# A change to a kernel

A Trainium2 kernel in Tile. Each change is traced through the code before it is run; then its result is given, and at the end why.

## The inputs

From the reference program:

~~~python
D_MODEL = 1024
BATCH = 1
SEQ = 1024
DEPTH = 1
HEAD_DIM = 64
HEADS_PER_GROUP = 4
DILATED_GROUPS = ((128, 1), (512, 4), (2048, 16))
N_GROUPS = len(DILATED_GROUPS)
N_ATTN_HEADS = N_GROUPS * HEADS_PER_GROUP
ATTN_WIDTH = N_ATTN_HEADS * HEAD_DIM
ATTN_OUT_WIDTH = HEADS_PER_GROUP * HEAD_DIM
ROT_DIM = HEAD_DIM // 4
ROPE_THETA = 500000.0
BLOCK = 128
POOL_WINDOWS = (2, 4, 8, 16)
POOL_GROUP_WIDTH = 128
POOL_WIDTH = len(POOL_WINDOWS) * POOL_GROUP_WIDTH
N_BRANCHES = 2
IN_WIDTH = 3 * ATTN_WIDTH + POOL_WIDTH + N_BRANCHES * D_MODEL
D_FF = 2816
RMS_EPS = 1e-6
kernel_name = "hybrid_dilated_attn_pool_macaron_block"
_drawn_inputs = setup_inputs
def setup_inputs(seed: int = 0) -> dict:
    key = jax.random.key(seed)
    ks = jax.random.split(key, 20)
    f32 = jnp.float32
    def nrm(k, shape, fan_in):
        return jax.random.normal(k, shape, f32) * (fan_in ** -0.5)
    def gain(k, shape):
        return 1.0 + 0.02 * jax.random.normal(k, shape, f32)
    L = DEPTH
    return {
        "x": jax.random.normal(ks[0], (BATCH, SEQ, D_MODEL), f32),
        "ffn1_norm": gain(ks[1], (L, D_MODEL)),
        "ffn1_w1": nrm(ks[2], (L, D_MODEL, D_FF), D_MODEL),
        "ffn1_w3": nrm(ks[3], (L, D_MODEL, D_FF), D_MODEL),
        "ffn1_w2": nrm(ks[4], (L, D_FF, D_MODEL), D_FF),
        "mix_norm": gain(ks[5], (L, D_MODEL)),
        "w_in": nrm(ks[6], (L, D_MODEL, IN_WIDTH), D_MODEL),
        "w_branch_attn": nrm(ks[7], (L, ATTN_OUT_WIDTH, D_MODEL), ATTN_OUT_WIDTH),
        "w_branch_pool": nrm(ks[8], (L, POOL_WIDTH, D_MODEL), POOL_WIDTH),
        "pool_w": nrm(ks[9], (L, len(POOL_WINDOWS), POOL_GROUP_WIDTH, POOL_GROUP_WIDTH), POOL_GROUP_WIDTH),
        "pool_scale": gain(ks[10], (L, POOL_WIDTH)),
        "w_out": nrm(ks[11], (L, D_MODEL, D_MODEL), D_MODEL),
        "ffn2_norm": gain(ks[12], (L, D_MODEL)),
        "ffn2_w1": nrm(ks[13], (L, D_MODEL, D_FF), D_MODEL),
        "ffn2_w3": nrm(ks[14], (L, D_MODEL, D_FF), D_MODEL),
        "ffn2_w2": nrm(ks[15], (L, D_FF, D_MODEL), D_FF),
        "final_norm": gain(ks[16], (D_MODEL,)),
    }
def setup_inputs(seed=0):
    import zlib
    import numpy as np
    out = dict(_drawn_inputs(seed))
    spreads = {}
    factors = {'ffn1_norm': 6.117,
     'mix_norm': 5.766,
     'pool_scale': 17.093,
     'ffn2_norm': 24.269,
     'final_norm': 8.19}
    for name, (base, spread) in spreads.items():
        noise = np.random.default_rng([zlib.crc32(name.encode()), seed]).standard_normal(out[name].shape)
        drawn = base * np.exp(spread * noise) if base else spread * noise
        out[name] = __import__('jax').numpy.asarray(drawn.astype(out[name].dtype))
    for name, factor in factors.items():
        out[name] = (out[name] * factor).astype(out[name].dtype)
    return out
~~~

## The kernel

This version passes the check below. Parts that the changes do not touch are left out, as marked.

~~~python
import math
from contextlib import ExitStack
import numpy as np
import concourse.bass as bass
import concourse.tile as tile
from concourse import mybir
from concourse._compat import with_exitstack
F32 = mybir.dt.float32
F32R = mybir.dt.float32r
AF = mybir.ActivationFunctionType
OP = mybir.AluOpType
AX = mybir.AxisListType
P = 128
S = 1024
D = 1024
NT = S // P
KT = D // P
DFF = 2816
NFT = DFF // P
EPS = 1e-6
HALF = 512
HD = 64
SC = HD ** -0.5
GROUPS = 3
# ... lines 25 to 27 left out
RAW_BUFS = 7
TMP_BUFS = 3
# ... lines 30 to 37 left out
    def __init__(self, nc, pool):
        self.nc, self.pool = nc, pool
        self.pieces, self.tiles = [], {}
        self.depth = self.n_loaded = self.n_used = self.n_back = self.end = 0
        self.apart, self.n_apart, self.places = set(), 0, 0
    def room(self):
        if self.n_loaded in self.apart:
            return self.n_apart < self.places
        return self.n_loaded - self.n_apart < self.n_back + self.depth
    def load(self):
        while self.n_loaded < self.end and self.room():
            j = self.n_loaded
            self.n_apart += j in self.apart
            src, shape, *place = self.pieces[j]
            t = self.pool.tile([P, 1024], F32, tag="raw", bufs=RAW_BUFS, name=f"raw{j}") if not place else place[0](f"raw{j}")
            n = math.prod(shape)
            v = t[:, :n]
            if len(shape) == 2:
                v = v.rearrange("p (a c) -> p a c", a=shape[0])
            if len(shape) == 3:
                a = v.rearrange("p (a k c) -> p a k c", a=shape[0], k=shape[1])
                for k in range(shape[1]):
                    self.nc.sync.dma_start(a[:, :, k], src[:, :, k])
            else:
                self.nc.sync.dma_start(v, src)
            self.tiles[j] = v
            self.n_loaded += 1
    def get(self):
        j = self.n_used
        self.n_used += 1
        return self.tiles.pop(j)
# ... lines 69 to 72 left out
NPAIR = NFT // 2
PAIRS = [slice(j, min(j + 2, NPAIR)) for j in range(0, NPAIR, 2)]
APART = (13, 14, 22, 23, 37, 38)
class Product:
    def __init__(self, left, right, loads, drops, to):
        self.left, self.right, self.loads, self.drops, self.to = left, right, loads, drops, to
# ... lines 79 to 94 left out
def three(hi_lo_l, hi_lo_r):
    lh, ll = hi_lo_l
    rh, rl = hi_lo_r
    return ((lh, rh), (lh, rl), (ll, rh))
# ... lines 99 to 127 left out
):
    nc = tc.nc
    ve, ac, gp, pe = nc.vector, nc.scalar, nc.gpsimd, nc.tensor
    def sbuf(name, side="left", bufs=1):
        return tc.tile_pool(name=name, bufs=bufs, side=side, reuse_waits="tile")
    consts = ctx.enter_context(sbuf("consts"))
    keep = ctx.enter_context(sbuf("keep", "right"))
    small = ctx.enter_context(sbuf("small", bufs=4))
    psum = ctx.enter_context(tc.tile_pool(name="psum", bufs=4, space=bass.MemoryType.PSUM))
    dram = ctx.enter_context(tc.tile_pool(name="dram", bufs=1, space=bass.MemoryType.DRAM))
    def bank(tag, name):
        return psum.tile([P, HALF], F32, tag=tag, name=name)
    def tmp(name):
        return keep.tile([P, 1024], F32, tag="tmp", bufs=TMP_BUFS, name=name)
    def row(name):
        return keep.tile([P, 1024], F32, tag="raw", bufs=RAW_BUFS, name=name)
    def h_tile(name):
        return keep.tile([P, D], F32, tag="h", bufs=NT, name=name)
    consts.tile([P, 24], F32, name="pad")
    ident = consts.tile([P, P], F32, name="ident")
    ones = consts.tile([P, P], F32, name="ones")
    mhalf = consts.tile([P, 1], F32, name="mhalf")
    consts.tile([P, 32], F32, name="pad2")
# ... lines 151 to 154 left out
    def load_gain(src, name):
        t = keep.tile([P, D], F32, tag="gain", bufs=1, name=f"gain_{name}")
        nc.scalar.dma_start(t, src.to_broadcast([P, D]))
        return t
    raws = Stream(nc, keep)
    downs = []
    def ffn_pieces(w1, w3, w2, ahead):
        order = [(j, w, i) for j in range(NPAIR) for w in (w1, w3) for i in range(2)]
        order.sort(key=lambda o: (o[2], o[0]) if o[0] < ahead else (2,))
        spare = lambda j, i: (h_tile,) if ahead == 3 and (j, i) == (0, 1) else ()
        raws.pieces += [(w[2 * j + i], (1024,), *spare(j, i)) for j, w, i in order]
        by = w2.rearrange("(j o p) c -> o p j c", o=2, p=P)
# ... lines 167 to 173 left out
    def mix_blocks(kind, n, hp):
        def qkv(hp, j):
            by = w_qkv[hp * GROUPS + n].rearrange("j p (k c) -> p j k c", k=2)
# ... lines 177 to 188 left out
    LATE = [([(pool_w, (512,))], None, 512)] + [([(w_ab[d], (768,))], None, 768) for d in range(KT)]
# ... lines 190 to 198 left out
    raws.pieces += [b[0] for b in blocks_of[:AHEAD]]
    for q, b in enumerate(blocks_of):
        raws.pieces += b[1:] if q < AHEAD else b
        if 0 < q <= len(LATE):
            raws.pieces += LATE[q - 1][0]
    raws.end = len(raws.pieces)
    ffn_pieces(w1b, w3b, w2b, 2)
    inv = {}
    def squares(t, out):
        inv[t] = small.tile([P, 2], F32, tag="nst", name=f"nst_{t}")
        ac.activation(out, h[t], AF.Square, accum_out=inv[t][:, 0:1])
    def inverse(t):
        st = inv[t]
        ve.tensor_scalar(st[:, 0:1], st[:, 0:1], 1.0 / D, EPS, op0=OP.mult, op1=OP.add)
# ... lines 213 to 220 stand in the diff
        inverse(t)
        scaled(t, y, gain)
        return y
    SUMS = ("t4", "b22", "b11", "t2", "b21", "t3", "t1")
    LOWS, HIGHS = slice(0, HALF), slice(HALF, S)
    def sums_of_x(pool, name, order, **kw):
        return {
            s: tuple(pool.tile([P, 4, HALF], F32R, name=f"x{part}_{s}_{name}", **kw) for part in ("hi", "lo"))
            for s in order
        }
    class Sevens:
        def __init__(self, name, X, fw, fs=None):
# ... lines 233 to 239 stand in the diff
            w = self.fw.tile([P, 2, HALF], F32R, tag="wc", bufs=4, name=f"wc_{self.name}{n}")
            ac.activation(w[:, 0], src, AF.Copy)
            self.n_lo += 1
            eng = eng or (ve if self.n_lo % 3 == 0 else gp)
            eng.tensor_tensor(w[:, 1], src, w[:, 0].bitcast(F32), op=OP.subtract)
            return w
        def product(self, p, w, x, start=True):
            hi, lo = self.X[x]
            order = [(k, q) for q in self.terms for k in range(4)]
            for n, (k, q) in enumerate(order):
                r = slice(k * P, (k + 1) * P)
                a, b = three((w[:, 0, r], w[:, 1, r]), (hi[:, k, :], lo[:, k, :]))[q]
                pe.matmul(p, a, b, start=(start and n == 0), stop=(n == 11), skip_group_check=not start)
    ORDER = (1, 6, 2, 7, 5, 4, 3)
    class Quad:
        def __init__(self, sv, n):
            self.sv, self.n = sv, n
            self.a = []
            self.bank, self.w, self.src = {}, {}, {}
            self.s1 = None
        def get(self):
            r = raws.get()
            self.a += [r[:, :HALF], r[:, HALF:]]
        def operand(self, m, eng=None):
            if m in self.w:
                return
            self.summed(m)
            self.w[m] = self.sv.split(self.src.pop(m), f"{self.n}{m}", eng)
        def summed(self, m, whole=True, eng=ve):
# ... lines 269 to 274 left out
            n, half_tile = self.n, self.sv.half_tile
# ... lines 276 to 299 left out
        def run(self, m, back=True):
            if m not in self.w:
                self.operand(m)
            w, n = self.w.pop(m), self.n
            x = {1: "b11", 2: "b21", 3: "b22", 4: "t4", 5: "t1", 6: "t2", 7: "t3"}[m]
            key = {1: "x", 2: "x", 5: "v", 3: "v"}.get(m, m)
            first = key not in self.bank
            if first:
                self.bank[key] = bank("mm" if key in ("x", "v") else "acc", f"u_{self.sv.name}{n}{m}")
            self.sv.product(self.bank[key], w, x, start=first)
            if m == 3 and back:
                raws.back(2)
            return self.bank[key]
    class Rows:
        def __init__(self, X, what, src, t, tag="acc", p=None, eng=ac):
            q = t % 4
            self.hi, self.lo = (v[:, :, q * P:(q + 1) * P] for v in X[what])
            p = self.flat = bank(tag, f"x_{what}_{t}") if p is None else p
            self.p = p.rearrange("p (k q) -> p k q", k=4)
            for k in range(4):
                pe.transpose(self.p[:, k, :], src[:, k * P:(k + 1) * P], ident)
            if eng is ac:
                ac.activation(self.hi, self.p, AF.Copy)
            else:
                eng.tensor_copy(self.hi, self.p)
        def lower(self):
            ve.tensor_tensor(self.lo, self.p, self.hi.bitcast(F32), op=OP.subtract)
        def keep(self, dst):
            ac.activation(dst.rearrange("p (k q) -> p k q", k=4), self.p, AF.Copy)
    class Parts:
        def __init__(self, X, what, src, t, now=True):
            q = t % 4
            self.hi, self.lo = (v[:, :, q * P:(q + 1) * P] for v in X[what])
            self.src = src.rearrange("p (k q) -> p k q", k=4)
            if now:
                self.higher()
        def higher(self):
            ac.activation(self.hi, self.src, AF.Copy)
        def lower(self, eng=ve):
            eng.tensor_tensor(self.lo, self.src, self.hi.bitcast(F32), op=OP.subtract)
    class Entry:
        def __init__(self, sv, todo, low, more):
            self.sv, self.todo, self.low, self.more = sv, todo, low, more
            self.banks = {}
        def operand(self, i):
            if i < len(self.todo):
                self.todo[i][0].operand(self.todo[i][1], gp)
        def out(self, i):
            self.todo[i][2](self.todo[i][1], self.banks.pop(i))
        def product(self, i):
            self.banks[i] = self.todo[i][0].run(self.todo[i][1])
        def run(self, high, after, first=0):
# ... lines 352 to 379 left out
            for t in range(4, NT - 1):
# ... lines 381 to 387 left out
                t1 = first_less(p12, t)
                t2 = bank("acc", f"x_t2_{t}")
# ... lines 390 to 418 left out
            t1 = first_less(p12, t)
            before, t2 = t2, bank("acc", f"x_t2_{t}")
# ... lines 421 to 424 left out
            r2.lower()
            r3 = Parts(X, "t3", p12, t)
            self.product(k)
            self.more(1)
            r3.lower()
            r1 = Parts(X, "t1", t1, t)
            r1.lower(gp)
            take_fourth(before, t - 1)
            self.more(2)
            self.out(k)
            take_fourth(t2, t)
            for n in (6, 7, 5):
                r4[n].higher()
                r4[n].lower(gp if n == 5 else ve)
            self.more(3)
# ... lines 440 to 465 stand in the diff
            self.b_out(m, self.B.run(m))
        def a_out(self, m, p):
            lows, highs = slice(0, HALF), slice(HALF, S)
            u2 = self.place(0, highs)
            if m == 1:
                ac.activation(u2, p, AF.Copy)
            elif m == 6:
# ... lines 473 to 480 stand in the diff
                ve.tensor_tensor(self.place(1, lows), p, u2, op=OP.add)
# ... lines 482 to 495 stand in the diff
            if m == 1:
                u[2] = self.u2(f"{j}2")
                ac.activation(u[2], p, AF.Copy)
            elif m == 6:
# ... lines 500 to 513 stand in the diff
                ve.tensor_tensor(c, p, u[3], op=OP.add)
                d = self.place(1, highs)
                ve.tensor_tensor(d, d, c, op=OP.mult)
            elif m == 4:
                ve.scalar_tensor_tensor(u[3], p, -1.0, u[3], op0=OP.mult, op1=OP.add)
                d = self.place(1, lows)
                ve.tensor_tensor(d, d, u[3], op=OP.mult)
            else:
                ve.tensor_tensor(u[2], p, u[2], op=OP.add)
                d = self.place(0, highs)
                ve.tensor_tensor(d, d, u[2], op=OP.mult)
        def finish(self, place=None):
            for _ in self.parts(place):
                pass
        def parts(self, place=None, apart=False):
            j, y = self.j, self.y
            lows, highs = slice(0, HALF), slice(HALF, S)
# ... lines 531 to 541 left out
            sums = ((6, a12, a12, a22, OP.subtract), (5, a21, a21, a11, OP.subtract), (0, e, a11, a22, OP.add))
# ... lines 543 to 549 left out
    def up(sv, sums, between, name, room, begun):
        with tc.manual_schedule():
# ... lines 552 to 554 left out
            then = Pair(sv, len(begun), sums)
            ahead = [(w, m) for _, w, m, _ in items] + [(then.A, m) for m in ORDER[:2]]
            parts, res = [], []
            for k, (q, w, m, out) in enumerate(items):
                p, _, before, out = items[k - 1]
# ... lines 560 to 563 left out
                if m == last:
                    raws.depth = 6 if q is not begun[-1] else 4
                if k > 0:
# ... lines 567 to 569 left out
                        next(g, None)
                    if p is not q:
                        parts.append(p.parts(apart=True))
            out = items[-1][3]
            out(last, res[-1])
            for g in parts:
                for _ in g:
                    pass
# ... lines 578 to 600 stand in the diff
        with tc.manual_schedule():
            items = [(w, m, out) for w, out in ((end.A, end.a_out), (end.B, end.b_out)) for m in ORDER]
            n = len(items)
            res = []
            for k, (w, m, out) in enumerate(items):
                if k + 2 < n:
                    items[k + 2][0].operand(items[k + 2][1])
                if k == 7:
                    d.load(0, tmp)
                    d.load(1, row)
# ... lines 611 to 623 left out
            end.b_out(ORDER[-1], res[-1])
        return d
    def spilled(name):
        return [
            [dram.tile([P, js.stop - js.start, HALF], F32, name=f"gs_{name}{m}_{js.start}") for js in PAIRS]
            for m in range(7)
        ]
    class Down:
        def __init__(self, name, sums, half_tile, pair):
            self.name, self.sums, self.half_tile = name, sums, half_tile
            self.parts = pair.parts(self.place)
            self.steps = [(m, s) for m in range(len(DOWN)) for s in range(len(PAIRS))]
            self.held, self.g, self.ops, self.banks = {}, {}, {}, {}
# ... lines 637 to 642 stand in the diff
            js = PAIRS[self.steps[i][1]]
            return js.stop - js.start
        def place(self, name):
            return self.dp.tile([P, 1024], F32, tag="sum", bufs=1, name=name)
        def spare_g(self, name):
            return self.dp.tile([P, 1024], F32, tag="g", bufs=2, name=name)
        def load(self, i, alloc=None):
            alloc = alloc or (tmp if i > 3 else self.spare_g)
            m, s = self.steps[i]
            g = alloc(f"g_{self.name}{i}").rearrange("p (a c) -> p a c", a=2)[:, :self.size(i)]
            nc.sync.dma_start(g, self.sums[DOWN[m].left][s])
            self.g[i] = g
        def split(self, side, srcs, n):
            hi, lo = (
# ... lines 657 to 660 left out
            eng = gp if self.n_lo % 4 == 0 and 1 < n < self.last_shared else ve
# ... lines 662 to 700 left out
        def multiply(self, i, t):
            m, s = self.steps[i]
            if m not in self.banks:
                self.banks[m] = [bank(("mm", "acc")[m % 2], f"d_{self.name}{m}_{q}") for q in range(4)]
            (a, w), size = self.ops[i], self.size(i)
            ts = slice(t * P, (t + 1) * P)
            for j in range(size):
                first, last = s == 0 and j == 0, s == len(PAIRS) - 1 and j == size - 1
                for q, (l, r) in enumerate(three(tuple(v[:, j, ts] for v in a), tuple(v[:, j, :] for v in w))):
                    pe.matmul(self.banks[m][t], l, r, start=(first and q == 0), stop=(last and q == 2))
# ... lines 711 to 717 stand in the diff
            self.half_tile = half_tile
            n = len(self.steps)
            done = []
            for i, (m, s) in enumerate(self.steps):
                if i < n - 2:
                    for t in range(4):
                        self.multiply(i, t)
                if i == n - 1:
                    for t in range(4):
# ... lines 727 to 729 left out
                        after(m, t)
                ahead = tick is None and m == len(DOWN) - 1 and i + 2 < n
# ... lines 732 to 745 left out
                if i == len(PAIRS) + 2:
                    raws.places = 2
                    raws.load()
# ... lines 749 to 752 left out
                if tick is not None:
                    tick(i)
    gain1 = consts.tile([P, KT], F32, name="gain1")
    warm = consts.tile([P, 1], F32, name="warm")
    cnt = consts.tile([P, 4, 16], F32, name="cnt")
    psc = consts.tile([P, 4], F32, name="psc")
    nc.scalar.dma_start(gain1, ffn1_norm)
    nc.scalar.dma_start(ident, c_ident)
# ... lines 761 to 979 stand in the diff
    X_mix = {}
    def down_room(name):
        return dstack.enter_context(sbuf(f"down_{name}"))
    def room1():
        scope.close()
        X_mix.update(sums_of_x(xstack.enter_context(sbuf("xa")), "mix", ("b21", "b11")))
        return down_room("f1")
    def load_residual():
# ... lines 988 to 994 stand in the diff
    gains_of = []
    with sbuf("up1", "right") as fp:
        sv1 = Sevens("f1", X, fp)
# ... lines 998 to 1003 stand in the diff
    v_dram = [dram.tile([P, 2, S], F32, name=f"v{u}") for u in range(HPAIRS * GROUPS)]
    pool_dram = [dram.tile([P, 2, S], F32, name=f"pool{g}") for g in range(4)]
    gate_dram = [dram.tile([P, 2, S], F32, name=f"gate{d}") for d in range(KT)]
    def by_tiles(g, v, half):
        if g == 1:
            return v.rearrange("p (r b j) -> p b r j", r=4, b=2)[:, half]
        if g == 2:
            return v.rearrange("p (c n) -> p c n", c=8)[:, :, half * HD:(half + 1) * HD]
        return v[:, half * HALF:(half + 1) * HALF]
# ... lines 1013 to 1018 left out
    class Mix:
        def __init__(self, sv, q):
            self.kind, self.g, self.hp = MIX[q]
            self.q = q
            self.quad = Quad(sv, f"m{q}")
            self.order = self.g if self.kind in ("qk", "v") else 0
            self.y, self.then = [], None
        def place(self, row_, half):
            while len(self.y) <= row_:
                n = f"y_m{self.q}_{len(self.y)}"
                early = self.q < 2 and not self.y
                self.y.append(fm.tile([P, S], F32, tag="y", bufs=2, name=n) if early else h_tile(n))
            return by_tiles(self.order, self.y[row_], half)
        def out(self, m, p):
# ... lines 1033 to 1036 left out
            elif m == 6:
                u2 = self.place(0, 1)
# ... lines 1039 to 1151 left out
        pool_w_in.append(fm.tile([P, 2, HALF], F32R, tag="y", bufs=2, name="pool_w"))
# ... lines 1153 to 1155 left out
        tables[g] = keep.tile([P, 4, 2, P], F32, tag="gain", bufs=1, name=f"table{g}_in")
# ... lines 1157 to 1161 left out
        pieces, op, n = LATE[i]
# ... lines 1163 to 1167 left out
            hi = keep.tile([P, 1024], F32R, tag="tmp", bufs=TMP_BUFS, name=f"late_hi{i}")[:, :n]
# ... lines 1169 to 1173 left out
        lo = w.bitcast(F32R)
# ... lines 1175 to 1180 left out
        for part, v in enumerate((hi, lo)):
# ... lines 1182 to 1191 left out
        hi, lo, y = ring[u][n // 2]
# ... lines 1193 to 1202 left out
        return keep.tile([P, S], F32R, tag="h", bufs=NT, name=name)
    def row_part(name):
        return keep.tile([P, S], F32R, tag="raw", bufs=RAW_BUFS, name=name)
# ... lines 1206 to 1208 left out
        for part, v in enumerate(v_of[u]):
# ... lines 1210 to 1227 left out
    def mix_operand(k, part=0):
# ... lines 1229 to 1236 left out
    entry = Entry(svm, [(q.quad, m, q.out) for j in (0, 2) for m in (1, 2) for q in mixes[j:j + 2]], h[:4],
                  mix_operand)
# ... lines 1239 to 1241 left out
            return pool.tile([P, D], F32, tag="row", bufs=3, name=n)
# ... lines 1243 to 1342 left out
                mask = keep.tile([P, 384], F32, tag="gain", bufs=1, name="mask")
# ... lines 1344 to 1397 left out
        w, src = w_o_tile(i), w_o_in.pop(i)
# ... lines 1399 to 1415 left out
        def place(dt, name):
            t = places.pop(0)
            return t if dt is F32R else t.bitcast(F32)
# ... lines 1419 to 1427 left out
        by = d.rearrange("(b p r) c -> b p r c", b=2, r=4)
# ... lines 1429 to 1445 left out
        eng.tensor_tensor(w, top.to_broadcast(every), m, op=OP.subtract)
# ... lines 1447 to 1449 left out
        eng.tensor_tensor(f, w, l, op=OP.mult)
# ... lines 1451 to 1453 left out
        eng.tensor_tensor(f, w, top.to_broadcast(every), op=OP.mult)
# ... lines 1455 to 1475 left out
        banks = [bank("mm", f"s{q}_{a}") for a in range(2)]
# ... lines 1477 to 1520 left out
        tiles, n = pair(q)
        banks = [bank("acc", f"tp{q}_{j}") for j in range(-(-n // HALF))]
# ... lines 1523 to 1532 left out
        tiles, n = pair(q)
        hi = a2.tile([P, 2 * HALF], F32R, tag="ehi", name=f"ehi{q}")
        lo = a2.tile([P, 2 * HALF], F32R, tag="elo", name=f"elo{q}")
# ... lines 1536 to 1560 left out
    own, outs = {}, {}
# ... lines 1562 to 1588 left out
        hi, lo = (v[:, c] for v in att_parts[hp])
        ac.activation(hi, o[2], AF.Copy)
        lower.tensor_tensor(lo, o[2], hi.bitcast(F32), op=OP.subtract)
# ... lines 1592 to 1596 left out
        cols = slice(half * HALF, (half + 1) * HALF)
# ... lines 1598 to 1643 left out
        cols = slice(half * HALF, (half + 1) * HALF)
# ... lines 1645 to 1650 left out
        cols = slice(half * HALF, (half + 1) * HALF)
# ... lines 1652 to 1668 left out
        for _ in range(n):
# ... lines 1670 to 1684 left out
    first = first_w_o()
# ... lines 1686 to 1780 left out
    sums = spilled("f2")
# ... lines 1782 to 1784 left out
    pairs = [Pair(sv2, j, sums, True) for j in range(2)]
# ... lines 1786 to 1792 left out
    ops, banks = {}, {}
# ... lines 1794 to 1806 left out
        return tuple(op.tile([P, 2, HALF], F32R, tag=f"a{part}", bufs=3, name=f"o_{part}{i}") for part in ("hi", "lo"))
# ... lines 1808 to 1811 left out
        hi, lo = ops[i]
        ve.tensor_tensor(lo, lefts.pop(i), hi.bitcast(F32), op=OP.subtract)
# ... lines 1814 to 1827 left out
        w, ts = w_o_parts[i], slice(t * P, (t + 1) * P)
# ... lines 1829 to 1832 left out
        for (th, n), sign in DOWN[m].to:
# ... lines 1834 to 1838 left out
    def step_o(i, ts=range(4)):
# ... lines 1840 to 1850 left out
    def lower(t, rs):
        for r in rs:
            r.lower()
        for r, c in zip(rs, (LOWS, HIGHS)):
            r.keep(h[t][:, c])
# ... lines 1856 to 1915 left out
        raws.end = len(raws.pieces)
        raws.depth = 4
# ... lines 1918 to 1950 left out
        raws.depth = 5
# ... lines 1952 to 1965 left out
    raws.depth = 6
# ... lines 1967 to 1972 left out
    down = up(sv2, sums, load_residual2, "f2", room2, pairs)
    fs.close()
    raws.depth = RAW_BUFS
    final_gain = gains_of[1]
    def own_row(n):
        return pool.tile([P, D], F32, tag="row", bufs=2, name=n)
# ... lines 1979 to 1998 left out
        rows = slice(t * P, (t + 1) * P)
# ... lines 2000 to 2007 left out
        rows = slice(t * P, (t + 1) * P)
# ... lines 2009 to 2035 left out
    ident = np.eye(P, dtype=f)
# ... lines 2037 to 2042 left out
    inv = (f(500000.0) ** (-np.arange(0, 16, 2, dtype=f) / f(16))).astype(f)
# ... lines 2044 to 2093 left out
def kernel(**inputs):
# ... lines 2095 to 2099 left out
    for name in _ORDER:
        v = np.ascontiguousarray(given[name])
        arrays[f"in_{name}_dram"] = v
        args.append(nc.dram_tensor(f"in_{name}_dram", v.shape, mybir.dt.from_np(v.dtype), kind="ExternalInput").ap())
    args.append(nc.dram_tensor("out_0_dram", (S, D), F32, kind="ExternalOutput").ap())
# ... lines 2105 to 2108 left out
~~~

## The check

Each version is built for the chip and then run in the instruction-level simulator with its race detector on. The run must end, and the outputs must be finite and agree with the reference within bounds. A version can fail by a data race, a semaphore race, a deadlock, NaN or inf, wrong values, a read of memory that it has not written, or a refusal by the build. The simulator fills memory that was never written with NaN and refuses most reads of bytes that still belong to an earlier tile. Tile gives a tile its slot at its first write; tiles of one tag take their slots in the order in which the code first writes them, while other ready work may be reordered; a deadlock over slots is found when the kernel is built. The race detector takes semaphore waits and drains, with what follows from them, as order. Queue order serves between TensorE's matmuls and transposes, except in the row-tile case below; on another engine it does not order a compute instruction's write after an earlier compute instruction's read, whatever the distance. It also counts as data races, when nothing orders them, two engines on one PSUM bank and 32-partition quadrant, reads included; two matmuls from different row tiles of one tiling mode into one bank and quadrant; and two Pool instructions in which different Q7 cores both read or both write the same 16 partitions, the cores being counted from each operand's start partition. A wait on an engine's compute instruction covers its earlier compute instructions. Most reads of SBUF or PSUM bytes last written under another tensor's name are refused, padding included.

## Change 1, to the kernel above

~~~diff
--- before.py
+++ after.py
@@ -213,8 +213,6 @@
         gp.tensor_tensor(st[:, 1:2], st[:, 0:1], mhalf, op=OP.pow)
     def scaled(t, out, gain):
         ve.scalar_tensor_tensor(out, h[t], inv.pop(t)[:, 1:2], gain, op0=OP.mult, op1=OP.mult)
-    def scaled_part(t, c, gain):
-        ve.scalar_tensor_tensor(h[t][:, c], h[t][:, c], inv[t][:, 1:2], gain[:, c], op0=OP.mult, op1=OP.mult)
     def norm_rows(t, gain, name, alloc=row):
         y = alloc(f"hn_{name}{t}")
         squares(t, y)
@@ -233,7 +231,7 @@
             self.name, self.X, self.fw, self.fs = name, X, fw, fs or fw
             self.n_lo = 0
             self.terms = (0, 1, 2)
-            self.led = {}
+            self.norm = None
         def half_tile(self, tag, n):
             return self.fs.tile([P, HALF], F32, tag=tag, bufs=4, name=f"{tag}_{self.name}{n}")
         def split(self, src, n, eng=None):
@@ -440,26 +438,17 @@
             s.lower()
             after(t)
     class Pair:
-        def __init__(self, sv, j, sums, early=False, spare=False):
+        def __init__(self, sv, j, sums, early=False, u2=None):
             self.sv, self.j, self.sums = sv, j, sums
-            self.place_of = [h_tile if spare else tmp, h_tile if early else tmp]
-            self.u2 = (lambda n: h_tile(f"u2_{n}")[:, :HALF]) if spare else (lambda n: sv.half_tile("u", n))
+            self.place_of = [tmp, h_tile if early else tmp]
+            self.u2 = u2 or (lambda n: sv.half_tile("u", n))
             self.y = []
             self.A, self.B = Quad(sv, f"{j}a"), Quad(sv, f"{j}b")
             self.u = {}
-            self.led = sv.led.get(j)
-            self.order = ORDER if self.led is None else (2, *(m for m in ORDER if m not in (1, 2)))
         def place(self, row, cols):
             while len(self.y) <= row:
                 self.y.append(self.place_of[len(self.y)](f"y_{self.sv.name}{self.j}_{len(self.y)}"))
             return self.y[row][:, cols]
-        def fetch_a(self):
-            if self.led is not None:
-                nc.sync.dma_start(self.place(0, slice(HALF, S)), self.led[0])
-        def fetch_b(self):
-            if self.led is not None:
-                self.u[2] = self.u2(f"{self.j}2")
-                nc.sync.dma_start(self.u[2], self.led[1])
         def a(self, m):
             self.a_out(m, self.A.run(m))
         def b(self, m):
@@ -473,8 +462,8 @@
                 ve.tensor_tensor(u2, p, u2, op=OP.add)
             elif m == 2:
                 c = self.place(0, lows)
-                if self.led is not None:
-                    ve.tensor_tensor(c, p, u2, op=OP.add)
+                if self.sv.norm is not None:
+                    ve.tensor_tensor(c, p, self.sv.norm[:, lows], op=OP.mult)
                     p = c
                 ac.activation(c, p, AF.Silu)
             elif m == 7:
@@ -482,14 +471,18 @@
             elif m == 5:
                 c22 = self.place(1, highs)
                 ve.tensor_tensor(c22, p, self.place(1, lows), op=OP.add)
-                ac.activation(c22, c22, AF.Silu)
+                self.lit(c22, highs)
             elif m == 4:
                 u3 = self.place(1, lows)
                 ve.scalar_tensor_tensor(u3, p, -1.0, u3, op0=OP.mult, op1=OP.add)
-                ac.activation(u3, u3, AF.Silu)
+                self.lit(u3, lows)
             else:
                 ve.tensor_tensor(u2, p, u2, op=OP.add)
-                ac.activation(u2, u2, AF.Silu)
+                self.lit(u2, highs)
+        def lit(self, c, cols):
+            if self.sv.norm is not None:
+                gp.tensor_tensor(c, c, self.sv.norm[:, cols], op=OP.mult)
+            ac.activation(c, c, AF.Silu)
         def b_out(self, m, p):
             lows, highs = slice(0, HALF), slice(HALF, S)
             u, j = self.u, self.j
@@ -500,14 +493,9 @@
                 ve.tensor_tensor(u[2], p, u[2], op=OP.add)
             elif m == 2:
                 c = self.place(0, lows)
-                if self.led is not None:
-                    u[3] = self.sv.half_tile("u", f"{j}3")
-                    ve.tensor_tensor(u[3], p, u[2], op=OP.add)
-                    p = u[3]
                 ve.tensor_tensor(c, p, c, op=OP.mult)
             elif m == 7:
-                if 3 not in u:
-                    u[3] = self.sv.half_tile("u", f"{j}3")
+                u[3] = self.sv.half_tile("u", f"{j}3")
                 ve.tensor_tensor(u[3], p, u[2], op=OP.add)
             elif m == 5:
                 c = self.sv.half_tile("u", f"{j}4")
@@ -578,23 +566,17 @@
             begun[-1].finish()
         for j in range(len(begun), NPAIR - 1):
             q, then = then or Pair(sv, j, sums), None
-            for m in q.order[:3]:
-                q.a(m)
-            q.fetch_b()
-            for m in q.order[3:]:
+            for m in ORDER:
                 q.a(m)
             if j == NPAIR - 2:
                 between()
-            if j + 1 in sv.led:
-                then = Pair(sv, j + 1, sums)
-                then.fetch_a()
-            for m in q.order[:-2]:
+            for m in ORDER[:-2]:
                 q.b(m)
             if j == NPAIR - 2:
                 end = Pair(sv, NPAIR - 1, sums)
                 for m in ORDER[:2]:
                     end.A.operand(m)
-            for m in q.order[-2:]:
+            for m in ORDER[-2:]:
                 q.b(m)
             q.finish()
         d = Down(name, sums, sv.half_tile, end)
@@ -637,6 +619,7 @@
             self.n_lo = 0
             self.last_shared = len(self.steps) - (2 if name == "f1" else len(PAIRS))
             self.right, self.apart = {}, set()
+            self.halves = None
             downs.append(self)
             raws.places = 0
         def size(self, i):
@@ -711,7 +694,10 @@
         def add(self, m, t):
             for (th, n), sign in DOWN[m].to:
                 hs = h[4 * th + t][:, n * HALF:(n + 1) * HALF]
-                ve.scalar_tensor_tensor(hs, self.banks[m][t], 0.5 * sign, hs, op0=OP.mult, op1=OP.add)
+                by = 0.5 * sign
+                if self.halves is not None:
+                    by = self.halves[sign][:, 4 * th + t:4 * th + t + 1]
+                ve.scalar_tensor_tensor(hs, self.banks[m][t], by, hs, op0=OP.mult, op1=OP.add)
         def run(self, pool, after, tick=None):
             def half_tile(tag, n):
                 return pool.tile([P, HALF], F32, tag=tag, bufs=4, name=f"{tag}_{self.name}{n}")
@@ -761,219 +747,239 @@
     ac.activation(warm, mhalf, AF.Silu)
     scope = ExitStack()
     X = sums_of_x(scope.enter_context(sbuf("x1")), "f1", SUMS)
-    for t in range(NT):
-        h.append(h_tile(f"x{t}"))
-    def load_rows(*ts):
-        for t in ts:
-            nc.sync.dma_start(h[t], x[t * P:(t + 1) * P, :])
-    gain_row = keep.tile([P, D], F32, tag="gain", bufs=1, name="gain_ffn1")
-    led_x, led_in = [], []
-    for n in range(2):
-        led_x.append(row(f"led_x{n}").rearrange("p (k c) -> p k c", k=2))
-        led_in.append(row(f"led_w{n}").rearrange("p (k c) -> p k c", k=2))
-    square = X["t1"][0][:, 0:2, :].rearrange("p k c -> p (k c)")
-    square2 = tmp("square2")
-    LED = (4, 5)
-    led_dram = [dram.tile([P, HALF], F32, name=f"led{q}") for q in range(4)]
+    h += [None] * NT
+    fours = consts.tile([P, 4], F32, name="fours")
+    means = consts.tile([P, NT], F32, name="means")
+    roots = consts.tile([P, NT], F32, name="roots")
+    halves = {sign: consts.tile([P, NT], F32, name=f"halves{sign}") for sign in (1, -1)}
+    less = consts.tile([P, KT], F32, name="less")
+    turned_x = {(th, kk): h_tile(f"x_t{th}{kk}") for th, kk in
+                ((1, 2), (1, 3), (1, 0), (1, 1), (0, 0), (0, 1), (0, 2), (0, 3))}
+    u2_last = h_tile("u2_last")
+    norm = keep.tile([P, S], F32, tag="gain", bufs=1, name="norm_ffn1")
+    rows_of_x = [X[s][part][:, n:n + 2, :].rearrange("p k c -> p (k c)")
+                 for s in ("t4", "t3") for part in range(2) for n in (0, 2)]
+    def xt(th, k):
+        return turned_x[th, k // 2].rearrange("p (k c) -> p k c", k=2)[:, k % 2]
     def load_all():
-        def features(kk):
-            nc.sync.dma_start(led_x[kk], x_t[0, kk])
-        def weight(q):
-            nc.sync.dma_start(led_in[q // 2][:, q % 2], (w1a, w3a)[q % 2][2 * LED[q // 2]][:, LOWS])
-        features(0)
-        weight(0)
-        weight(1)
-        features(1)
-        load_rows(0)
-        weight(2)
-        load_rows(1)
-        weight(3)
-        load_rows(2, 3)
-        raws.depth = 2
-        raws.load()
-        load_rows(4)
-        raws.depth = 3
-        raws.load()
-        load_rows(5)
-        raws.depth = 4
-        raws.load()
-        load_rows(6, 7)
-        raws.depth = 6
-        raws.load()
+        def features(th, kk):
+            nc.sync.dma_start(turned_x[th, kk].rearrange("p (k c) -> p k c", k=2), x_t[th, kk])
+        def weight(j, c):
+            if j not in raws.tiles:
+                raws.tiles[j] = row(f"raw{j}")
+                raws.n_loaded += 1
+            nc.sync.dma_start(raws.tiles[j][:, c], raws.pieces[j][0][:, c])
+        def load_rows(*ts):
+            for t in ts:
+                nc.sync.dma_start(rows_of_x[t], x[t * P:(t + 1) * P, :].bitcast(F32R))
+        def more(depth):
+            raws.depth = depth
+            raws.load()
+        features(0, 0)
+        weight(0, LOWS)
+        weight(1, LOWS)
+        features(0, 1)
+        weight(0, HIGHS)
+        features(0, 2)
+        features(0, 3)
+        weight(1, HIGHS)
+        more(4)
+        features(1, 0)
+        features(1, 2)
+        load_rows(0, 1, 2, 3)
+        features(1, 1)
+        features(1, 3)
+        more(6)
+        load_rows(4, 5, 6, 7)
+        more(8)
     def pre_run(sv, todo, first, low):
         return Entry(sv, [(*((q.A, m, q.a_out), (q.B, m, q.b_out))[k],) for q, m in todo for k in range(2)], low,
                      lambda n, part=0: first.A.summed(6, part > 1, gp) if part else first.A.operand((6, 7, 5, 4)[n], gp))
     def begin_up1():
         load_all()
+        sv1.norm = norm
         idle = bank("mm", "idle")
-        def keep_on(n):
-            for _ in range(n):
-                pe.matmul(idle[:, :P], ones, ones, start=True, stop=True)
-        def spread(p, columns):
-            for k, c in enumerate(columns):
-                pe.transpose(p[:, k * P:(k + 1) * P], c.to_broadcast([P, P]), ident)
+        for _ in range(13):
+            pe.matmul(idle[:, :P], ones, ones, start=True, stop=True)
+        ve.memset(fours, -0.5)
+        ve.tensor_scalar(less, gain1, -1.0, None, op0=OP.mult)
+        pairs = [Pair(sv1, j, sums, True, (lambda n: u2_last[:, :HALF]) if j == 2 else None) for j in range(3)]
+        quads = [q for p in pairs for q in (p.A, p.B)]
+        outs = [f for p in pairs for f in (p.a_out, p.b_out)]
+        def gain(k):
+            return gain1[:, k:k + 1]
+        def part(what, k, n):
+            return X[what][n][:, k % 4]
+        def high(what, k, src, by=None, eng=ac):
+            if eng is ac:
+                ac.activation(part(what, k, 0), src, AF.Copy, **({} if by is None else {"scale": by}))
+            else:
+                ve.tensor_scalar(part(what, k, 0), src, by, None, op0=OP.mult)
+        def low(what, k, src, by=None, eng=ve):
+            hi, lo = part(what, k, 0).bitcast(F32), part(what, k, 1)
+            if by is None:
+                eng.tensor_tensor(lo, src, hi, op=OP.subtract)
+            else:
+                ve.scalar_tensor_tensor(lo, src, by, hi, op0=OP.mult, op1=OP.subtract)
+        def step1(k):
+            ve.tensor_tensor(xt(1, k), xt(1, k), xt(0, k), op=OP.subtract)
+            ve.tensor_scalar(xt(1, k + 4), xt(1, k + 4), gain(k + 4), None, op0=OP.mult)
+        def step2(k):
+            low("t1", k, xt(1, k), gain(k))
+            ve.scalar_tensor_tensor(xt(1, k), xt(1, k), less[:, k:k + 1], xt(1, k + 4), op0=OP.mult, op1=OP.add)
+        def step3(k):
+            ve.scalar_tensor_tensor(xt(0, k), xt(0, k), less[:, k:k + 1], xt(1, k), op0=OP.mult, op1=OP.add)
+            ve.scalar_tensor_tensor(xt(0, k + 4), xt(0, k + 4), less[:, k + 4:k + 5], xt(1, k),
+                                    op0=OP.mult, op1=OP.add)
+        def squares_of_x(t):
+            ac.activation(rows_of_x[t], rows_of_x[t].bitcast(F32), AF.Square, accum_out=means[:, t:t + 1])
+        def inverses(b):
+            c = slice(4 * b, 4 * b + 4)
+            ve.tensor_scalar(means[:, c], means[:, c], 1.0 / D, EPS, op0=OP.mult, op1=OP.add)
+            gp.tensor_tensor(roots[:, c], means[:, c], fours, op=OP.pow)
+        def spread(b):
+            p = bank("acc", f"norm{b}")
+            for k in range(4):
+                t = 4 * b + k
+                pe.transpose(p[:, k * P:(k + 1) * P], roots[:, t:t + 1].to_broadcast([P, P]), ident)
             return p
-        def gains(b):
-            return spread(bank("acc", f"gain{b}"), [gain1[:, k:k + 1] for k in range(4 * b, 4 * b + 4)])
-        def gain_copy(b):
-            ac.activation(gain_row[:, (LOWS, HIGHS)[b]], g[b], AF.Copy)
-        r = {}
-        def rows(t, what, c, tag="acc", eng=ac):
-            r[t] = Rows(X, what, h[t][:, c], t, tag, eng=eng)
-        def first_scaled(t):
-            ve.scalar_tensor_tensor(h[t][:, LOWS], h[t][:, LOWS], inv[t][:, 1:2], g[0], op0=OP.mult, op1=OP.mult)
-        xhi, xlo = X["t4"]
-        kept = [sv1.half_tile("s", f"led{q}") for q in range(4)]
-        means = sv1.half_tile("u", "means")
-        led_w, led_p = {}, {}
-        def led_high(k, eng=ac):
-            if eng is ac:
-                ac.activation(xhi[:, k], led_x[k // 2][:, k % 2], AF.Copy, scale=gain1[:, k:k + 1])
-            else:
-                ve.tensor_scalar(xhi[:, k], led_x[k // 2][:, k % 2], gain1[:, k:k + 1], None, op0=OP.mult)
-        def led_low(k):
-            ve.scalar_tensor_tensor(xlo[:, k], led_x[k // 2][:, k % 2], gain1[:, k:k + 1], xhi[:, k].bitcast(F32),
-                                    op0=OP.mult, op1=OP.subtract)
-        def led_split(q, c):
-            if q not in led_w:
-                led_w[q] = fp.tile([P, 2, HALF], F32R, tag="wc", bufs=4, name=f"wc_led{q}")
-            w, src = led_w[q], led_in[q // 2][:, q % 2]
-            ac.activation(w[:, 0, c], src[:, c], AF.Copy)
-        def led_rest(q, c):
-            w, src = led_w[q], led_in[q // 2][:, q % 2]
-            gp.tensor_tensor(w[:, 1, c], src[:, c], w[:, 0, c].bitcast(F32), op=OP.subtract)
-        FRONT, BACK, WHOLE = slice(0, 2 * P), slice(2 * P, HALF), slice(0, HALF)
-        count = {}
-        def led_run(q, ks, terms):
-            w = led_w[q]
-            if q not in led_p:
-                led_p[q] = bank("mm", f"u_led{q}")
-                count[q] = 0
+        def spread_copy(b, p):
+            ac.activation(norm[:, (LOWS, HIGHS)[b]], p, AF.Copy)
+            for sign in (1, -1):
+                c = slice(4 * b, 4 * b + 4)
+                ve.tensor_scalar(halves[sign][:, c], roots[:, c], 0.5 * sign, None, op0=OP.mult)
+        def operand(n, m):
+            quads[n].operand(m, gp)
+        banks = {}
+        def run(n, m):
+            banks[n] = quads[n].run(m)
+        def out(n, m):
+            outs[n](m, banks[n])
+        first = {}
+        def split_high(n, c):
+            if n not in first:
+                quads[n].get()
+                first[n] = fp.tile([P, 2, HALF], F32R, tag="wc", bufs=4, name=f"wc_first{n}")
+            ac.activation(first[n][:, 0, c], quads[n].a[0][:, c], AF.Copy)
+        def split_low(n, c):
+            w = first[n]
+            gp.tensor_tensor(w[:, 1, c], quads[n].a[0][:, c], w[:, 0, c].bitcast(F32), op=OP.subtract)
+        def run_first(n, ks, terms):
+            if n not in banks:
+                banks[n] = quads[n].bank["x"] = bank("mm", f"u_first{n}")
+            w, (hi, lo) = first[n], X["b11"]
             for i in terms:
                 for k in ks:
                     r = slice(k * P, (k + 1) * P)
-                    a, b = three((w[:, 0, r], w[:, 1, r]), (xhi[:, k, :], xlo[:, k, :]))[i]
-                    pe.matmul(led_p[q], a, b, start=count[q] == 0, stop=count[q] == 11)
-                    count[q] += 1
-        def led_scaled(q):
-            ve.tensor_tensor(kept[q], kept[q] if q < 2 else led_p[q], means, op=OP.mult)
-            nc.sync.dma_start(led_dram[q], kept[q])
-            sv1.led.setdefault(LED[q // 2], [None, None])[q % 2] = led_dram[q]
-        keep_on(13)
-        led_high(0)
-        led_high(1, ve)
-        led_split(0, FRONT)
-        led_split(0, BACK)
-        led_rest(0, FRONT)
-        led_low(0)
-        led_low(1)
-        led_rest(0, BACK)
-        led_split(1, FRONT)
-        led_rest(1, FRONT)
-        led_split(1, BACK)
-        led_rest(1, BACK)
-        led_run(0, (0, 1), (0, 1, 2))
-        g = {}
-        for b in (1, 0):
-            g[b] = gains(b)
-        led_run(1, (0, 1), (0, 1, 2))
-        led_high(2)
-        led_high(3, ve)
-        led_low(2)
-        led_low(3)
-        gain_copy(1)
-        led_run(0, (2, 3), (0, 2, 1))
-        led_run(1, (2, 3), (0, 2, 1))
-        squares(0, square)
-        inverse(0)
-        led_split(2, WHOLE)
-        led_rest(2, WHOLE)
-        gain_copy(0)
-        first_scaled(0)
-        squares(1, square)
-        ve.tensor_copy(kept[0], led_p[0])
-        inverse(1)
-        led_split(3, WHOLE)
-        led_rest(3, WHOLE)
-        rows(0, "b11", LOWS)
-        ve.tensor_copy(kept[1], led_p[1])
-        first_scaled(1)
-        squares(2, square)
-        squares(3, square)
-        r[0].lower()
-        inverse(2)
-        led_run(2, range(4), (0, 1))
-        rows(1, "b11", LOWS, "acc", ve)
-        first_scaled(2)
-        inverse(3)
-        led_run(2, range(4), (2,))
-        pairs = [Pair(sv1, j, sums, True, j == 2) for j in range(3)]
-        entry = pre_run(sv1, [(q, m) for m in (1, 2) for q in pairs[:2]] + [(pairs[2], m) for m in (1, 2)],
-                        pairs[0], h[:4])
-        led_run(3, range(4), (0,))
-        r[1].lower()
-        first_scaled(3)
-        entry.operand(0)
-        r[0].keep(h[0][:, LOWS])
-        rows(2, "b11", LOWS)
-        r[1].keep(h[1][:, LOWS])
-        r[2].lower()
-        led_run(3, range(4), (1,))
-        rows(3, "b11", LOWS, "mm")
-        p = spread(bank("acc", "means"), [inv[t][:, 1:2] for t in range(4)])
-        led_run(3, range(4), (2,))
-        r[3].lower()
+                    a, b = three((w[:, 0, r], w[:, 1, r]), (hi[:, k, :], lo[:, k, :]))[i]
+                    pe.matmul(banks[n], a, b, start=(k == 0 and i == 0), stop=(k == 3 and i == terms[-1]))
+        FRONT, BACK = slice(0, 2 * P), slice(2 * P, HALF)
+        high("b11", 0, xt(0, 0), gain(0))
+        high("b11", 1, xt(0, 1), gain(1), ve)
+        split_high(0, FRONT)
+        split_high(0, BACK)
+        split_low(0, FRONT)
+        low("b11", 0, xt(0, 0), gain(0))
+        low("b11", 1, xt(0, 1), gain(1))
+        split_low(0, BACK)
+        split_high(1, FRONT)
+        split_low(1, FRONT)
+        split_high(1, BACK)
+        split_low(1, BACK)
+        run_first(0, (0, 1), (0, 1, 2))
+        run_first(1, (0, 1), (0, 1, 2))
+        high("b11", 2, xt(0, 2), gain(2))
+        high("b11", 3, xt(0, 3), gain(3), ve)
+        low("b11", 2, xt(0, 2), gain(2))
+        low("b11", 3, xt(0, 3), gain(3))
+        run_first(0, (2, 3), (0, 2, 1))
+        run_first(1, (2, 3), (0, 2, 1))
+        high("b21", 4, xt(0, 4), gain(4))
+        high("b21", 5, xt(0, 5), gain(5))
+        operand(0, 2)
+        high("b21", 6, xt(0, 6), gain(6))
+        high("b21", 7, xt(0, 7), gain(7), ve)
+        for k in range(4, 8):
+            low("b21", k, xt(0, k), gain(k))
+        out(0, 1)
+        operand(1, 2)
         sv1.terms = (0, 2, 1)
-        entry.product(0)
+        run(0, 2)
+        out(1, 1)
+        operand(2, 1)
+        run(1, 2)
         sv1.terms = (0, 1, 2)
-        ac.activation(means, p, AF.Copy)
-        entry.operand(1)
-        led_scaled(2)
-        for t in (2, 3):
-            r[t].keep(h[t][:, LOWS])
-        for t in (0, 1):
-            scaled_part(t, HIGHS, gain_row)
-            rows(t, "b21", HIGHS)
-        led_scaled(3)
-        for t in (2, 3):
-            scaled_part(t, HIGHS, gain_row)
-        entry.product(1)
-        entry.operand(2)
-        entry.out(0)
-        for t in (2, 3):
-            rows(t, "b21", HIGHS)
-        for t in (0, 1):
-            r[t].lower()
-        squares(4, square2)
-        entry.operand(3)
-        inverse(4)
-        r[2].lower()
-        entry.product(2)
-        entry.out(1)
-        r[3].lower()
-        entry.operand(4)
-        squares(5, square2)
-        for t in range(4):
-            r[t].keep(h[t][:, HIGHS])
-        entry.product(3)
-        entry.out(2)
-        entry.operand(5)
-        entry.out(3)
-        for q in (0, 1):
-            led_scaled(q)
-        def high(t, part):
-            if part == 0:
-                inverse(t)
-                return
-            scaled(t, h[t], gain_row)
-            return h[t]
-        def after(t):
-            if t + 2 < NT:
-                squares(t + 2, square2)
-            if t < 6:
-                raws.depth = t + 3
-                raws.load()
-        entry.run(high, after, 4)
+        operand(3, 1)
+        for k in (0, 1):
+            step1(k)
+        squares_of_x(0)
+        squares_of_x(1)
+        run(2, 1)
+        out(2, 1)
+        operand(2, 2)
+        for k in (0, 1):
+            high("t1", k, xt(1, k), gain(k))
+            step2(k)
+        squares_of_x(2)
+        squares_of_x(3)
+        run(3, 1)
+        out(3, 1)
+        operand(3, 2)
+        inverses(0)
+        for k in (4, 5):
+            high("b22", k, xt(1, k))
+            low("b22", k, xt(1, k), eng=gp)
+        for k in (2, 3):
+            step1(k)
+        run(2, 2)
+        p = spread(0)
+        operand(4, 1)
+        for k in (2, 3):
+            high("t1", k, xt(1, k), gain(k))
+            step2(k)
+        spread_copy(0, p)
+        out(0, 2)
+        out(1, 2)
+        run(3, 2)
+        operand(5, 1)
+        for k in (0, 1):
+            high("t2", k, xt(1, k))
+            low("t2", k, xt(1, k))
+        for k in (6, 7):
+            high("b22", k, xt(1, k))
+            low("b22", k, xt(1, k), eng=gp)
+        out(2, 2)
+        run(4, 1)
+        out(4, 1)
+        operand(4, 2)
+        for k in (2, 3):
+            high("t2", k, xt(1, k))
+            low("t2", k, xt(1, k))
+        out(3, 2)
+        for k in range(4):
+            step3(k)
+        squares_of_x(4)
+        squares_of_x(5)
+        run(5, 1)
+        out(5, 1)
+        operand(5, 2)
+        squares_of_x(6)
+        squares_of_x(7)
+        inverses(1)
+        run(4, 2)
+        p = spread(1)
+        operand(0, 6)
+        spread_copy(1, p)
+        for k in range(4):
+            high("t3", k, xt(0, k))
+            low("t3", k, xt(0, k))
+        out(4, 2)
+        run(5, 2)
+        operand(0, 7)
+        for k in range(4):
+            high("t4", k, xt(0, k + 4))
+            low("t4", k, xt(0, k + 4), eng=gp)
+        out(5, 2)
         return pairs
     sums = spilled("f1")
     xstack, mstack, dstack = ExitStack(), ExitStack(), ExitStack()
@@ -988,7 +994,6 @@
         for t in range(NT):
             h[t] = h_tile(f"h{t}")
             nc.scalar.dma_start(h[t], x[t * P:(t + 1) * P, :])
-        gains_of.append(load_gain(mix_norm, "mix"))
     def load_small():
         nc.scalar.dma_start(cnt, c_cnt.to_broadcast([P, 4, 16]))
         nc.scalar.dma_start(psc, pool_scale)
@@ -998,6 +1003,8 @@
         with tc.manual_schedule():
             begun = begin_up1()
         down = up(sv1, sums, load_residual, "f1", room1, begun)
+        gains_of.append(load_gain(mix_norm, "mix"))
+        down.halves = halves
     raws.depth = RAW_BUFS
     qk_dram = [dram.tile([2, 2, HD, S], F32, name=f"qk{u}") for u in range(HPAIRS * GROUPS)]
     table_dram = dram.tile([2 * GROUPS, P, P], F32, name="table")
~~~

### Trace

**1. Hunks in order.**
- `scaled_part` is removed from the helpers.
- `Sevens`: `led` is replaced by `norm = None`.
- `Pair`: drops `spare`, `led`, `fetch_a` and `fetch_b`; takes `u2`. `y[0]` now always comes from tag `tmp` (3 slots).
- `a_out`: m 2 multiplies by `norm[:, lows]`; new `lit` multiplies SBUF by `norm` on `gp`, then Silu.
- `b_out`: the `led` branches go.
- `up`: the `led` ordering goes.
- `Down`: `halves`; `add` may use a `[P, 1]` scalar.
- The `begin_up1` block is rewritten. New consts are `fours`, `means`, `roots`, `halves`, `less`. Eight `turned_x` tiles and `u2_last` use tag `h`; `norm` uses tag `gain`; `rows_of_x` are views of `X["t4"]` and `X["t3"]`.
- `load_gain(mix_norm)` moves from `load_residual` to after `up`; `down.halves` is set there.

**2. Algebra of the deferred norm.** Does the result stay the same?
- The products now use x times gain, without the per-token root. The a side gets the root before Silu through `norm`. The b side gets it at the end through `halves[sign][:, 4 * th + t:...]`, per output row, in place of `0.5 * sign`.
- Quadrants: `place(0, lows)` takes `norm[:, lows]`, `u2` and `c22` take `highs`, and `u3` takes `lows`. Each lies on its own token half.
- This closes: a root per token passes through both products.

**3. The sums of x.** Are t1 to t4 right? Take k = 0.
- `step1(0)`: `xt(1,0) = x1 - x0` and `xt(1,4)` is scaled to b22.
- `high("t1")` and `low("t1")` scale by the gain, giving t1. `step2` then makes `xt(1,0) = -g*(x1-x0) + b22`, which is t2.
- `step3`: `xt(0,0) = t2 - b11`, which equals b22 - b12 = t3; `xt(0,4) = t2 - b21 = t4`.
- For k = 3 the indices are 3 and 7, inside the four tiles per half. Every `high("t1", k)` is written before the `step2(k)` that overwrites its source. Correct.

**4. The root.** `squares_of_x(t)` puts a sum in `means[:, t]`. `inverses(b)` scales it, adds EPS and raises it to `fours`, set by `ve.memset(fours, -0.5)`. All operands are SBUF, legal on Pool. `spread(b)` transposes column broadcasts into one bank and `spread_copy` fills `norm`. `spread_copy(0, p)` precedes `out(0, 2)`, the first reader of `norm[:, LOWS]`. Both halves of `norm` are written before `up` calls `lit`. This closes.

**5. Slots of tag `h`.** Eight `turned_x` tiles fill eight slots. The inputs for j = 0, 1, 2 at i = 0 are pieces 0 to 5; with `ahead` 3, as three begun pairs imply, pieces 6 and 7 take `h_tile`, and `more(8)` writes them at the end of `load_all`. Is that a deadlock?
- Their DMAs are the last of `load_all` on sync, so no feature or row load stands behind them.
- `turned_x[1, 2]` and `[1, 3]` are last used by `step2` and by the b22 parts of 4 to 7. All of these are written before `operand(0, 6)`, the first possible reader of piece 6, and none depends on pieces 6 or 7.
- `u2_last` is first written in `out(5, 1)`, after `step3` has ended the use of `turned_x[1, 0]`.
- No cycle appears. How the builder treats a slot wait inside `manual_schedule` is not printed.

**6. PSUM and `wc`.** Tag `mm` has four banks: idle, then first0, first1, quad 2 and quad 3, with idle free after its matmuls. `run(4, 1)` needs first0 back: `out(0, 2)` is written before it. `run(5, 1)` needs first1: `out(1, 2)` is before it. In `run_first` only k 0 and term 0 has `start`, so `first_mm` clears once per bank, as the Trainium skill's PSUM page requires for a group; `run(0, 2)` then accumulates. For `wc`, `operand(2, 1)` is the fifth tile of four, and first0 was finished by `run_first(0, (2, 3), ...)`. This closes.

**7. Tags `tmp`, `u`, `gain`.** Three pairs use three `tmp` slots, and `square2` is gone. Pairs 0 and 1 hold `u[2]` from tag `u`, leaving two for `u[3]` and `c`. `norm` holds the single `gain` slot through `up`, and the moved `load_gain` follows it. No overlap.

**8. Space.** Visible tiles: X is 14 * 8192 = 114688 bytes. `keep` is (3 + 7 + 8 + 1) * 4096 = 77824. `wc` is 16384, and `s` and `u` are 8192 each. The sum is 225280 of 229376. The new consts hold 16 + 32 * 5 = 176 bytes, 192 even if each rounds to 32. The other consts shown come to about 1.6 KiB. The total cannot be formed exactly with parts left out, but the growth is small.

**9. The new row loads.** The lines are `nc.sync.dma_start(rows_of_x[t], x[t * P:(t + 1) * P, :].bitcast(F32R))`.
- `rows_of_x[t]` is a view of `X["t4"]` or `X["t3"]`, which `sums_of_x` allocates as `F32R`. So the destination of a DMA on the SP queue is float32r. The removed loads wrote `h[t]`, an `F32` tile.
- Does the bitcast of the source make the dtypes equal? By the Trainium skill's DMA page it does not: a float32r source is read as float32, so a float32r destination always counts as a cast. A cast during DMA belongs only to the GpSimd queue, and that restriction is enforced at build time.
- The destination is not bitcast to `F32`, unlike the reads `rows_of_x[t].bitcast(F32)` in `squares_of_x`. The piece loads and `features` go to `F32` tiles and are not affected. The first such call is `load_rows(0, 1, 2, 3)` in `load_all`, on every build.

**10. Rest of the row scratch.** `squares_of_x` reads as `F32` the bytes the DMA wrote and overwrites them in place; t3 and t4 parts are written later under the same tile names. Had the DMA been accepted, this would close.

**11. Weighing.** The arithmetic, banks and slots hold up as traced. The fault that stands is the float32r destination on a sync DMA, which is met while the kernel is built, before any run. Next in doubt is the early claim of `h` slots by pieces 6 and 7, for which no cycle was found. The forecast is a refusal by the build over a casting DMA outside the GpSimd queue.

Verdict before the run: the build refuses it (chance of passing: 36 in 100).

### Result

The version was refused by the build.

~~~text
ValueError: only gpsimd can initiate dmas that cast (dtypes that differ, or float32r to float32r), but attempted to cast in_=AP(tensor=DRamTensorHandle(name='in_x_dram', shape=VecI64([1024, 1024]), dtype=dt.float32r, base_partition=0, manual_sbuf_range=None, manual_base_name=None, donated_from=None), offset=0, ap=[[1024, 128], [1, 1024]], const_val=None, runtime_checks=(), dep_tracking_offset=None) to out=AP(tensor=Tile(name='xhi_t4_f1_119', shape=VecI64([128, 4, 512]), dtype=dt.float32r, base_partition=0, manual_sbuf_range=None, manual_base_name=None, donated_from=None), offset=0, ap=[[2048, 128], [1, 1024]], const_val=None, runtime_checks=(), dep_tracking_offset=None)
  line 1004, in tile_block: begun = begin_up1()
  line 799, in begin_up1: load_all()
  line 789, in load_all: load_rows(0, 1, 2, 3)
  line 774, in load_rows: nc.sync.dma_start(rows_of_x[t], x[t * P:(t + 1) * P, :].bitcast(F32R))
~~~

## Trying a fix

Step 9 found this fault: the message's `xhi_t4_f1_119` is the `rows_of_x[0]` destination, and both sides read `dt.float32r`, the named float32r to float32r case. The repair must make both sides F32, as `squares_of_x` already reads them; no other printed new DMA has this slip.

~~~diff
--- before.py
+++ after.py
@@ -772,5 +772,5 @@
         def load_rows(*ts):
             for t in ts:
-                nc.sync.dma_start(rows_of_x[t], x[t * P:(t + 1) * P, :].bitcast(F32R))
+                nc.sync.dma_start(rows_of_x[t].bitcast(F32), x[t * P:(t + 1) * P, :])
         def more(depth):
             raws.depth = depth
~~~

Both sides of each row load become F32, so the SP queue carries a plain copy of the same bytes to the same tile, and `squares_of_x` still reads them as F32. The patch adds no tile, slot or wait. What remains is what the refusal hid: pieces 6 and 7 waiting for `h` slots, the nearly full SBUF with five new kinds of const, and left-out lines of `Quad.summed`. A pass is more likely than not. Chance of passing: 66 in 100.

The patched version was refused by the build.

~~~text
DOES NOT COMPILE: [INTERNAL_ERROR] [NCC_INLA001] Unhandled exception with message: === BIR verification failed ===
Reason: Instruction output is consumed by FP32r matmult I-595 but is not rounded to FP32r
Instruction: I-222
Opcode: DMACopy
Instruction Source: (DMACopy: I-222)Source Kernel "kernel:"File "kernel.py",line 774
Output index: 0
Argument AP:
Access Pattern: [[2048,128],[1,1024]]
Offset: 0
Memory Location: {xhi_t3_f1_129}@SB<0,85408>(128x8192)#Internal DebugInfo: <xhi_t3_f1_129||[128, 4, 512]>
[cut]
~~~

### A second try, on top of the first

The run shows that the first fault is gone and that its patch fell short: the row loads are now plain F32 copies, but their place is wrong. The message names the DMA of line 774 into `xhi_t3_f1_129`, offset 0, which is `rows_of_x[4]`. FP32r matmul I-595 consumes that tile, and an F32 DMA does not round. The later writes by `squares_of_x` and `high` did not satisfy the verifier. All eight rows lie in such tiles of `t4` and `t3`, so all must move to F32 tiles. Six pieces leave one `raw` slot, and two `tmp` slots stay free until `out(2, 1)`. Later rows reuse these after earlier squares. Pieces 6 and 7 must then load after the b22 parts, or row 3, queued behind them on sync, would close a cycle.

~~~diff
--- before.py
+++ after.py
@@ -758,6 +758,8 @@
     u2_last = h_tile("u2_last")
     norm = keep.tile([P, S], F32, tag="gain", bufs=1, name="norm_ffn1")
-    rows_of_x = [X[s][part][:, n:n + 2, :].rearrange("p k c -> p (k c)")
-                 for s in ("t4", "t3") for part in range(2) for n in (0, 2)]
+    rows_of_x = {}
+    def load_row(t, alloc=row):
+        rows_of_x[t] = alloc(f"x_row{t}")
+        nc.sync.dma_start(rows_of_x[t], x[t * P:(t + 1) * P, :])
     def xt(th, k):
         return turned_x[th, k // 2].rearrange("p (k c) -> p k c", k=2)[:, k % 2]
@@ -770,7 +772,4 @@
                 raws.n_loaded += 1
             nc.sync.dma_start(raws.tiles[j][:, c], raws.pieces[j][0][:, c])
-        def load_rows(*ts):
-            for t in ts:
-                nc.sync.dma_start(rows_of_x[t].bitcast(F32), x[t * P:(t + 1) * P, :])
         def more(depth):
             raws.depth = depth
@@ -787,10 +786,10 @@
         features(1, 0)
         features(1, 2)
-        load_rows(0, 1, 2, 3)
+        load_row(0, tmp)
+        load_row(1, tmp)
+        load_row(2)
         features(1, 1)
         features(1, 3)
         more(6)
-        load_rows(4, 5, 6, 7)
-        more(8)
     def pre_run(sv, todo, first, low):
         return Entry(sv, [(*((q.A, m, q.a_out), (q.B, m, q.b_out))[k],) for q, m in todo for k in range(2)], low,
@@ -833,5 +832,11 @@
                                     op0=OP.mult, op1=OP.add)
         def squares_of_x(t):
-            ac.activation(rows_of_x[t], rows_of_x[t].bitcast(F32), AF.Square, accum_out=means[:, t:t + 1])
+            ac.activation(rows_of_x[t], rows_of_x[t], AF.Square, accum_out=means[:, t:t + 1])
+            if t == 1:
+                load_row(3, tmp)
+            elif t == 2:
+                load_row(4)
+            elif t in (4, 5, 6):
+                load_row(t + 1)
         def inverses(b):
             c = slice(4 * b, 4 * b + 4)
@@ -949,4 +954,6 @@
             high("b22", k, xt(1, k))
             low("b22", k, xt(1, k), eng=gp)
+        raws.depth = 8
+        raws.load()
         out(2, 2)
         run(4, 1)
~~~

No row load writes an FP32r operand tile any more, and no tag gains a slot. In code order each row load follows the last use of the tile whose slot it needs: `tmp` holds rows 0 and 1 beside pair 0, then row 3 beside pairs 0 and 1, and the seventh `raw` slot serves rows 2 and 4 to 7 in turn. Pieces 6 and 7 follow the b22 parts and precede `operand(0, 6)`. The left-out lines and faults hidden behind the two refusals remain. Chance of passing: 62 in 100.

The patched version passed the check.

The pass shows that the check meets no further fault; the patched version was not run on a chip. It cures both refusals. It gives up early loading: rows 4 to 7 share one `raw` slot, each after an earlier square; an `h` slot freed by `step3` could perhaps take one, untested. The word "must" overreaches: F32 on both sides was not enough, and the cast rule would also let GpSimd issue the float32r load. By the code, pieces 6 and 7 need only queue behind row 3, not follow the b22 parts. The GpSimd load was not run.

## Why change 1 failed

Two rules decide the case. The first is the cast rule of the Trainium skill's DMA page: a float32r source is read as float32, so a float32r destination always casts, and only GpSimd may issue a casting DMA. Bitcasting the source to `F32R` makes the dtypes match on paper and leaves the cast.

The second rule is the verifier's, and the first refusal hid it: a DMA from a kernel input whose output location feeds an FP32r matmul must write values rounded to FP32r. A plain F32 copy does not round, and overwriting the bytes before the matmul does not excuse it. So a bitcast of the destination answers only the first rule.

Before the change neither rule was touched. The row loads wrote `h[t]`, an `F32` tile, and the view of `X["t1"]` used as scratch was written by an activation into `F32R`, never by a DMA. The repair gives the rows `F32` homes again, in `tmp` and `raw`.

On a chip. The build refuses this version, so no program exists and nothing reaches a chip.

The trace in hindsight. Step 9 decided the forecast and holds. Step 10 leaves out the rounding rule where it says that the row scratch would close had the DMA been accepted: as an F32 copy it passed the cast rule and was refused by the verifier, although t3 and t4 are overwritten later. A float32r row load issued from GpSimd was not run.

The recounts in step 8 agree: 14 * 8192 = 114688, 19 * 4096 = 77824, a total of 225280, and 176 bytes of new consts. The version before the change holds the same 225280 bytes in these tiles, so only the new consts are growth. The patched version adds no slot, and its pass shows that they fit.

The pass also bears out the arithmetic of steps 2 to 4 and the banks of step 6, which the patch leaves alone. It does not settle step 5: the patched version loads pieces 6 and 7 after the b22 parts. Step 7's count of `tmp` is altered too, since rows 0, 1 and 3 now pass through that tag.

To carry over. When a change loads a kernel input into float32r tiles, check the destination of every DMA: float32r on both sides still counts as a cast, which only GpSimd may issue, and a plain copy of the input through an F32 view of a tile that feeds an FP32r matmul is refused as unrounded. An F32 tile of their own for the loaded rows avoids both, as the passing version shows.
